# A change to a kernel

A Trainium2 kernel in Tile. Each change is traced through the code before it is run; then its result is given, and at the end why.

## The inputs

From the reference program:

~~~python
D_MODEL = 1024
BATCH = 1
SEQ = 1024
DEPTH = 1
N_ATTN_HEADS = 8
HEAD_DIM = 64
ATTN_WIDTH = N_ATTN_HEADS * HEAD_DIM
N_CONV_GROUPS = 8
CONV_GROUP_DIM = 64
CONV_WIDTH = N_CONV_GROUPS * CONV_GROUP_DIM
CONV_KSIZE = 3
D_FF = 2816
Q_BLOCK = 128
N_SUBLAYERS = 3
N_MOD = 3
EPS = 1e-6
FFN_RES_WEIGHT = 0.5
MIX_IN_WIDTH = 3 * CONV_WIDTH + 3 * ATTN_WIDTH + 2 * D_MODEL
kernel_name = "hybrid_shortconv_stickbreaking_macaron_block"
_drawn_inputs = setup_inputs
def setup_inputs(seed: int = 0) -> dict:
    key = jax.random.key(seed)
    ks = jax.random.split(key, 24)
    f32 = jnp.float32
    L, D = DEPTH, D_MODEL
    def nrm(k, shape, s):
        return jax.random.normal(k, shape, f32) * s
    return {
        "x": nrm(ks[0], (BATCH, SEQ, D), 1.0),
        "c": nrm(ks[1], (BATCH, D), 1.0),
        "w_ada": nrm(ks[2], (L, D, N_SUBLAYERS * N_MOD * D), 0.5 * D ** -0.5),
        "b_ada": nrm(ks[3], (L, N_SUBLAYERS * N_MOD * D), 0.02),
        "norm1_g": 1.0 + nrm(ks[4], (L, D), 0.02),
        "ffn1_w_gu": nrm(ks[5], (L, D, 2 * D_FF), D ** -0.5),
        "ffn1_w_down": nrm(ks[6], (L, D_FF, D), D_FF ** -0.5),
        "norm2_g": 1.0 + nrm(ks[7], (L, D), 0.02),
        "w_mix_in": nrm(ks[8], (L, D, MIX_IN_WIDTH), D ** -0.5),
        "b_merge": nrm(ks[9], (L, 2, D), 0.02),
        "conv_w": nrm(ks[10], (L, CONV_KSIZE, CONV_WIDTH), CONV_KSIZE ** -0.5),
        "w_conv_out": nrm(ks[11], (L, CONV_WIDTH, D), CONV_WIDTH ** -0.5),
        "w_attn_out": nrm(ks[12], (L, ATTN_WIDTH, D), ATTN_WIDTH ** -0.5),
        "w_out": nrm(ks[13], (L, D, D), D ** -0.5),
        "norm3_g": 1.0 + nrm(ks[14], (L, D), 0.02),
        "ffn2_w_gu": nrm(ks[15], (L, D, 2 * D_FF), D ** -0.5),
        "ffn2_w_down": nrm(ks[16], (L, D_FF, D), D_FF ** -0.5),
        "final_g": 1.0 + nrm(ks[17], (D,), 0.02),
    }
def setup_inputs(seed=0):
    import zlib
    import numpy as np
    out = dict(_drawn_inputs(seed))
    spreads = {}
    factors = {'norm1_g': 8.0,
     'norm2_g': 7.217,
     'b_merge': 8.0,
     'norm3_g': 64.0,
     'final_g': 8.093,
     'w_attn_out': 3.04}
    for name, (base, spread) in spreads.items():
        noise = np.random.default_rng([zlib.crc32(name.encode()), seed]).standard_normal(out[name].shape)
        drawn = base * np.exp(spread * noise) if base else spread * noise
        out[name] = __import__('jax').numpy.asarray(drawn.astype(out[name].dtype))
    for name, factor in factors.items():
        out[name] = (out[name] * factor).astype(out[name].dtype)
    return out
~~~

## The kernel

This version passes the check below.

~~~python
from contextlib import ExitStack
import concourse.bass as bass
import concourse.tile as tile
from concourse import mybir
from concourse._compat import with_exitstack
F32 = mybir.dt.float32
F32R = mybir.dt.float32r
AF = mybir.ActivationFunctionType
ALU = mybir.AluOpType
P = 128
T = 1024
D = 1024
KT = D // P
HALF = 512
NF = 22
NH = 8
EPS = 1e-6
C_BADA, C_N1, C_N2, C_N3, C_FG, C_BM, C_CW, C_END = 0, 72, 80, 88, 96, 104, 120, 132
BANKS = {"za": 3, "fb": 2, "dn": 2, "st": 1}
PAGES = {"R": 8, "U": 16, "H": 8, "X": 4, "WR": 3, "WS": 7}
BLOCKS = ("B11", "B21", "T2", "T1", "T3", "B22", "T4")
SLOT = {"B11": 0, "B21": 1, "B22": 2, "T1": 3, "T2": 4, "T3": 5, "T4": 6}
PAIRS = [(f, f + 1) for f in range(2, NF, 2)]
GROUPS_DN = ((0, 1, 2, 3), (4, 5, 6), (7, 8, 9))
GROUPS = (((0, 3), (1, 2)), ((4,), (5,), (6,), (7,)))
LAG = 2
LEAD = 0.2
CHUNK = 4
PRE = 6
FILL0 = 0.9
FILL = 0.74
GLAG = 8
LASTO = 4
LASTC = (512, 768, 1024)
PEST = 4
XK = 6
LNEXP = "natural_log_exp_and_others"
def hcols(h):
    return slice(h * HALF, (h + 1) * HALF)
@with_exitstack
def block_kernel(
    ctx: ExitStack,
    tc: tile.TileContext,
    xT: bass.AP,
    c_row: bass.AP,
    vecs: bass.AP,
    w_ada: bass.AP,
    w_gu1: bass.AP,
    w_dc1: bass.AP,
    w_ds1: bass.AP,
    w_mix: bass.AP,
    w_v: bass.AP,
    w_co: bass.AP,
    w_ao: bass.AP,
    w_o: bass.AP,
    w_gu2: bass.AP,
    w_dc2: bass.AP,
    w_ds2: bass.AP,
    outT: bass.AP,
):
    nc = tc.nc
    dma = nc.sync.dma_start
    act = nc.scalar.activation
    cp = ctx.enter_context(tc.tile_pool(name="cp", bufs=1))
    big = ctx.enter_context(tc.tile_pool(name="big", bufs=8))
    tp = ctx.enter_context(tc.tile_pool(name="tp", bufs=2))
    ps = ctx.enter_context(tc.tile_pool(name="ps", bufs=1, space=bass.MemoryType.PSUM))
    dram = ctx.enter_context(tc.tile_pool(name="dram", bufs=1, space=bass.MemoryType.DRAM))
    def page(tag, name, dt=F32):
        return big.tile([P, T], dt, tag=tag, bufs=PAGES[tag], name=name)
    def bank(tag, name):
        return ps.tile([P, HALF], F32, tag=tag, bufs=BANKS[tag], name=name)
    def tmp(tag, name, dt=F32):
        return tp.tile([P, HALF], dt, tag=tag, bufs=2, name=name)
    def split(raw, name, tag="WS", lo=nc.vector, behind=None):
        wh = page(tag, f"{name}h", F32R)
        wl = page(tag, f"{name}l", F32R)
        with tc.issue_after(behind) if behind else ExitStack():
            nc.scalar.copy(out=wh, in_=raw)
            lo.tensor_tensor(out=wl, in0=raw, in1=wh.bitcast(F32), op=ALU.subtract)
        return wh, wl
    def load_split(src, name, tag="WS"):
        raw = page("WR", f"{name}r")
        dma(out=raw, in_=src)
        return split(raw, name, tag)
    def halves(pg, w=HALF):
        return pg[:, :w], pg[:, w:2 * w]
    def put_split(hi, lo, src):
        nc.scalar.copy(out=hi, in_=src)
        nc.vector.tensor_tensor(out=lo, in0=src, in1=hi.bitcast(F32), op=ALU.subtract)
    class Whole:
        def __init__(self, hi, lo):
            self.hi, self.lo = hi, lo
        def at(self, c):
            return self.hi[:, c], self.lo[:, c]
    class Halves:
        def __init__(self, tag, name):
            self.pages = [None, None]
            self.tag, self.name = tag, name
        def new(self, h):
            tag = self.tag[h] if isinstance(self.tag, tuple) else self.tag
            self.pages[h] = page(tag, f"{self.name}{h}", F32R)
            return halves(self.pages[h])
        def at(self, c):
            h, o = divmod(c.start, HALF)
            w = c.stop - c.start
            hi, lo = halves(self.pages[h])
            return hi[:, o:o + w], lo[:, o:o + w]
    def prod(out, terms, first=True, last=True, more=False):
        n = len(terms)
        for i, (l, r) in enumerate(terms):
            mm = nc.tensor.matmul(out, l, r, start=first and not more and i == 0, stop=last and i == n - 1,
                                  skip_group_check=more)
        return mm.ins
    def steps(out, ts):
        for i in range(0, len(ts), CHUNK):
            prod(out, ts[i:i + CHUNK], i == 0, i + CHUNK >= len(ts))
            yield
    def term(whl, idx, u, cols):
        hi, lo = whl
        uh, ul = u.at(cols)
        w = slice(idx * P, (idx + 1) * P)
        return [(hi[:, w], uh), (hi[:, w], ul), (lo[:, w], uh)]
    def terms(whl, idx, us, cols):
        return [t for kt, u in enumerate(us) for t in term(whl, idx + kt, u, cols)]
    act_last = {}
    def act_table(name, after):
        with tc.issue_after(after):
            return nc.scalar.preload_act_table_set(name).ins
    nc.scalar.preload_act_table(AF.Silu)
    R = []
    acc = page("WS", "acc_a")
    cb = page("WS", "cb")
    vec = cp.tile([P, C_END], F32, name="vec")
    crow = page("WS", "crow")[0:1, :]
    dma(out=crow, in_=c_row)
    for kt in range(KT):
        r = page("R", f"x{kt}")
        dma(out=r[:, :HALF], in_=xT[kt, :, :HALF])
        R.append(r)
    dma(out=vec, in_=vecs)
    ident = cp.tile([P, P], F32, name="ident")
    nc.gpsimd.memset(ident, 1.0)
    nc.gpsimd.affine_select(out=ident, in_=ident, pattern=[[-1, P]], compare_op=ALU.is_equal,
                            fill=0.0, base=0, channel_multiplier=1)
    mask1 = cp.tile([P, P], F32, name="mask1")
    nc.gpsimd.memset(mask1, 0.0)
    nc.gpsimd.affine_select(out=mask1, in_=mask1, pattern=[[-1, P]], compare_op=ALU.is_gt,
                            fill=1.0, base=0, channel_multiplier=1)
    onesd = cp.tile([P, P], F32, name="onesd")
    nc.gpsimd.memset(onesd, 1.0 / D)
    ones1 = cp.tile([1, P], F32, name="ones1")
    nc.gpsimd.memset(ones1, 1.0)
    epsb = cp.tile([P, 1], F32, name="epsb")
    nc.gpsimd.memset(epsb, EPS)
    mods = [cp.tile([P, KT], F32, name=f"mod{m}") for m in range(9)]
    def ada_block(m, nb, tag, behind=None):
        w = page(tag, f"wa{m}_{nb}")
        act_last["ada"] = dma(out=w, in_=w_ada[m * KT + nb]).ins
        with tc.issue_after(behind) if behind else ExitStack():
            nc.vector.scalar_tensor_tensor(out=w, in0=w, scalar=1.0, in1=cb, op0=ALU.mult, op1=ALU.mult,
                                           accum_out=mods[m][:, nb:nb + 1])
    def ada_bias(m, c=slice(0, KT)):
        nc.vector.tensor_add(out=mods[m][:, c], in0=mods[m][:, c],
                             in1=vec[:, C_BADA + 8 * m + c.start:C_BADA + 8 * m + c.stop])
    def scale_gain(a, m, gcol, c=slice(0, KT)):
        nc.vector.scalar_tensor_tensor(out=a[:, c], in0=mods[m][:, c], scalar=1.0,
                                       in1=vec[:, gcol + c.start:gcol + c.stop], op0=ALU.add, op1=ALU.mult)
    gain = [cp.tile([P, KT], F32, name=f"gain{s}") for s in range(3)]
    def ada(m, tag):
        for nb in range(KT):
            ada_block(m, nb, tag)
        ada_bias(m)
        if m % 3 == 1:
            scale_gain(gain[m // 3], m, (C_N1, C_N2, C_N3)[m // 3])
        if m in (2, 8):
            nc.vector.tensor_scalar_mul(out=mods[m], in0=mods[m], scalar1=0.5)
    def ssq(acc, kt, c, nm, add=nc.vector, first=0):
        if kt == first:
            act(out=acc[:, c], in_=R[kt][:, c], func=AF.Square)
        else:
            s = tmp("sg", f"sq{nm}")
            act_last["ssq"] = act(out=s, in_=R[kt][:, c], func=AF.Square).ins
            add.tensor_tensor(out=acc[:, c], in0=acc[:, c], in1=s, op=ALU.add)
    def mean(acc, c, nm):
        v = bank("st", f"nv{nm}")[:, :c.stop - c.start]
        prod(v, [(onesd, acc[:, c])])
        return v
    def rstd(v, nm, w=HALF):
        y = tmp("ot", f"ny{nm}")[:, :w]
        a = tmp("ah", f"na{nm}")[:, :w]
        if "lnexp" not in act_last or act_last["lnexp"][0] is not act_last["silu"]:
            act_last["lnexp"] = (act_last["silu"], act_table(LNEXP, act_last["silu"]))
        with tc.issue_after(act_last["lnexp"][1]):
            act(out=a, in_=v, func=AF.Ln, bias=epsb, scale=1.0)
            act_last["rstd"] = act(out=y, in_=a, func=AF.Exp, scale=-0.5).ins
        nc.vector.scalar_tensor_tensor(out=a, in0=v, scalar=EPS, in1=y, op0=ALU.add, op1=ALU.mult)
        nc.vector.scalar_tensor_tensor(out=a, in0=a, scalar=-0.5, in1=y, op0=ALU.mult, op1=ALU.mult)
        nc.vector.scalar_tensor_tensor(out=y, in0=a, scalar=1.5, in1=y, op0=ALU.add, op1=ALU.mult)
        return y
    def modulate(dst, y, h, kt, a, b, lo_eng=None, behind=None):
        t = R[kt][:, hcols(h)]
        with tc.issue_after(behind) if behind else ExitStack():
            act_last["mod"] = nc.vector.scalar_tensor_tensor(out=t, in0=t, scalar=a[:, kt:kt + 1], in1=y,
                                                             op0=ALU.mult, op1=ALU.mult).ins
        hi, lo = dst.new(h)
        bias = b[:, kt:kt + 1]
        hi_ins = act(out=hi, in_=t, func=AF.Identity, bias=bias, scale=1.0).ins
        if lo_eng:
            act(out=t, in_=t, func=AF.Identity, bias=bias, scale=1.0)
            lo_eng.tensor_tensor(out=lo, in0=t, in1=hi.bitcast(F32), op=ALU.subtract)
        else:
            lo_ins = nc.vector.scalar_tensor_tensor(out=lo, in0=t, scalar=bias, in1=hi.bitcast(F32),
                                                    op0=ALU.add, op1=ALU.subtract).ins
            if h == 0 and kt == 1:
                act_last["hi"], act_last["lo"] = hi_ins, lo_ins
            return lo_ins
    def modulate_all(u, y, h, a, b):
        los = []
        for kt in range(KT):
            los.append(modulate(u[kt], y, h, kt, a, b, None, los[kt - 2] if kt >= 2 else None))
    def diff(eng, out, a, b):
        eng.tensor_tensor(out=out, in0=a, in1=b, op=ALU.subtract)
    def strassen(w1, w2, n, B, nm, sink):
        w = n * P
        (a11f, a12f), (a21f, a22f) = halves(w1, w), halves(w2, w)
        def part(name, src):
            hi, lo = halves(page("WS", f"{nm}{name}", F32R), w)
            put_split(hi, lo, src)
            return hi, lo
        a11 = part("a", a11f)
        s3f = tmp("al", f"{nm}s3")[:, :w]
        diff(nc.gpsimd, s3f, a11f, a21f)
        nc.gpsimd.tensor_tensor(out=a21f, in0=a21f, in1=a22f, op=ALU.add)
        diff(nc.gpsimd, a11f, a21f, a11f)
        a12 = part("d", a12f)
        s2 = part("b", a11f)
        diff(nc.gpsimd, a12f, a12f, a11f)
        s1 = part("e", a21f)
        s3 = part("c", s3f)
        s4 = part("g", a12f)
        a22 = part("f", a22f)
        def mm(b, a, block, more=False):
            hi, lo = a
            ts = []
            for k, (uh, ul) in enumerate(B[block]):
                c = slice(k * P, (k + 1) * P)
                ts += [(hi[:, c], uh), (hi[:, c], ul), (lo[:, c], uh)]
            prod(b, ts, more=more)
        def out(tag, b):
            t = tmp(tag, f"{nm}{tag}")
            nc.scalar.copy(out=t, in_=b)
            return t
        x, y, z = (bank(t, f"{nm}{t}") for t in ("za", "fb", "dn"))
        mm(x, a11, "B11")
        u1 = out("ot", x)
        mm(y, a12, "B21")
        sink("11", u1, y)
        mm(x, s2, "T2", True)
        u2 = out("ah", x)
        mm(z, s1, "T1")
        p5 = out("ot", z)
        mm(x, s3, "T3", True)
        sink("22", p5, x)
        mm(z, s4, "B22", True)
        sink("12", u2, z)
        mm(x, a22, "T4", True)
        sink("21", None, x)
    class Operand:
        def __init__(self, nm, tags, first=("U", "X")):
            self.nm, self.tags = nm, tags
            self.u = [Halves(first if kt < 4 else "U", f"{nm}u{kt}") for kt in range(KT)]
        def sums(self, b=None, hs=()):
            n = KT // 2
            self.B = {k: [] for k in BLOCKS}
            self.f = {}
            for kt in range(KT):
                for h in hs:
                    t = R[kt][:, hcols(h)]
                    act(out=t, in_=t, func=AF.Identity, bias=b[:, kt:kt + 1], scale=1.0)
            for j in range(n):
                for k, kt, h in (("B11", j, 0), ("B21", j + n, 0), ("B22", j + n, 1)):
                    self.B[k].append(halves(self.u[kt].pages[h]))
                (f11, f12), (f21, f22) = halves(R[j]), halves(R[j + n])
                diff(nc.vector, f11, f12, f11)
                diff(nc.vector, f12, f22, f12)
                diff(nc.vector, f22, f22, f11)
                diff(nc.vector, f21, f21, f22)
                for k, f in (("T1", f11), ("T3", f12), ("T2", f22), ("T4", f21)):
                    self.f[k, j] = f
        def split(self, *blocks):
            for k in blocks:
                for j in range(KT // 2):
                    t = halves(page(self.tags[k], f"{self.nm}{k}{j}", F32R))
                    put_split(*t, self.f[k, j])
                    self.B[k].append(t)
    class Ffn:
        def __init__(self, w_gu, w_dc, w_ds, gate, nm, ring, tags):
            self.w_gu, self.w_dc, self.w_ds, self.gate, self.nm, self.ring = w_gu, w_dc, w_ds, gate, nm, ring
            self.tags = {"B11": "U", "T2": "U", "B21": "U", "T3": tags, "T1": tags, "T4": "X", "B22": "U"}
            self.op = Operand(nm, self.tags)
            self.u = self.op.u
            self.w = {}
            self.hc = dram.tile([4, P, T], F32, name=f"{nm}hc_d")
            self.hd = dram.tile([len(PAIRS), 7, P, HALF], F32, name=f"{nm}hd_d")
        def load(self, f, tag="WS"):
            n = self.nm
            self.w[f] = (load_split(self.w_gu[f], f"{n}g{f}", tag), load_split(self.w_gu[NF + f], f"{n}u{f}", tag))
        def glu(self, f, h, bg, bu):
            n = self.nm
            s = tmp("sg", f"{n}sg{f}{h}")
            act_last["silu"] = act(out=s, in_=bg, func=AF.Silu).ins
            t = tmp("hf", f"{n}hf{f}{h}")
            nc.vector.tensor_mul(out=t, in0=s, in1=bu)
            dma(out=self.hc[f, :, hcols(h)], in_=t)
        def gu(self, f, h):
            n = self.nm
            bg = bank("za", f"{n}bg{f}{h}")
            bu = bank("fb", f"{n}bu{f}{h}")
            prod(bg, terms(self.w[f][0], 0, self.u, hcols(h)))
            prod(bu, terms(self.w[f][1], 0, self.u, hcols(h)))
            self.glu(f, h, bg, bu)
        def keep(self, p, ha, hb):
            n = self.nm
            (h11, h12), (h21, h22) = halves(ha), halves(hb)
            ta, tb = page(self.ring, f"{n}ta{p}"), page(self.ring, f"{n}tb{p}")
            (t1, t2), (t3, t4) = halves(ta), halves(tb)
            diff(nc.vector, t1, h12, h11)
            diff(nc.vector, t2, h22, t1)
            diff(nc.vector, t3, h22, h12)
            diff(nc.vector, t4, h21, t2)
            dma(out=self.hd[p, 0], in_=h11)
            for i, pg in ((1, hb), (3, ta), (5, tb)):
                dma(out=self.hd[p, i:i + 2].rearrange("b p c -> p b c"),
                      in_=pg.rearrange("p (b c) -> p b c", b=2))
        def pair(self, p):
            f1, f2 = PAIRS[p]
            n = self.nm
            g = {}
            def gate(i, a, b):
                t = g[i] = tmp("sg" if i[0] == i[1] else "hf", f"{n}g{i}{p}")
                if a is not None:
                    nc.vector.tensor_add(out=t, in0=a, in1=b)
                    b = t
                act_last["silu"] = act(out=t, in_=b, func=AF.Silu).ins
            ha, hb = page(self.ring, f"{n}ha{p}"), page(self.ring, f"{n}hb{p}")
            h = dict(zip(("11", "12", "21", "22"), halves(ha) + halves(hb)))
            def up(i, a, b):
                if a is None:
                    nc.vector.tensor_mul(out=h[i], in0=b, in1=g[i])
                    return
                nc.vector.tensor_add(out=h[i], in0=a, in1=b)
                nc.gpsimd.tensor_tensor(out=h[i], in0=h[i], in1=g[i], op=ALU.mult)
            for o, sink in ((0, gate), (NF, up)):
                w = []
                for f in (f1, f2):
                    w.append(page("WR", f"{n}w{o}_{f}"))
                    dma(out=w[-1], in_=self.w_gu[o + f])
                strassen(*w, KT // 2, self.op.B, f"{n}p{p}{o}", sink)
            self.keep(p, ha, hb)
        def down(self, src, done, keep=None, final=False):
            n = self.nm
            tags = dict(self.tags, T1="H", T3="H")
            off = 0
            for gi, ps_ in enumerate(GROUPS_DN):
                k = len(ps_)
                B = {}
                for b in BLOCKS:
                    B[b] = []
                    for p in ps_:
                        t = halves(page(tags[b], f"{n}{b}_{p}", F32R))
                        dma(out=t[1].bitcast(F32), in_=self.hd[p, SLOT[b]])
                        put_split(*t, t[1].bitcast(F32))
                        B[b].append(t)
                for q in range(KT // 2):
                    w = []
                    for dt in (2 * q, 2 * q + 1):
                        w.append(page("WR", f"{n}wd{gi}_{dt}"))
                        dma(out=w[-1][:, :2 * k * P], in_=self.w_ds[dt, :, off:off + 2 * k * P])
                    if gi == 0:
                        for dt in (2 * q, 2 * q + 1):
                            R[dt] = page("R", f"{n}r{dt}")
                            dma(out=R[dt], in_=src[dt])
                    def sink(i, a, b):
                        dt = 2 * q + int(i[0]) - 1
                        c = hcols(int(i[1]) - 1)
                        g = self.gate[:, dt:dt + 1]
                        if a is None:
                            nc.vector.scalar_tensor_tensor(out=R[dt][:, c], in0=b, scalar=g, in1=R[dt][:, c],
                                                           op0=ALU.mult, op1=ALU.add)
                            return
                        t = tmp("sg" if i[0] == i[1] else "hf", f"{n}d{gi}{q}{i}")
                        nc.vector.tensor_add(out=t, in0=a, in1=b)
                        act(out=t, in_=t, func=AF.Identity, scale=g)
                        nc.vector.tensor_tensor(out=R[dt][:, c], in0=R[dt][:, c], in1=t, op=ALU.add)
                    strassen(*w, k, B, f"{n}d{gi}{q}", sink)
                off += 2 * k * P
            hs = [Halves("U", f"{n}hc{f}") for f in range(2)]
            wd = [load_split(self.w_dc[f], f"{n}dc{f}") for f in range(2)]
            for h in range(2):
                for f in range(2):
                    hi, lo = hs[f].new(h)
                    dma(out=lo.bitcast(F32), in_=self.hc[f, :, hcols(h)])
                    put_split(hi, lo, lo.bitcast(F32))
            if final:
                sums = [page("X", f"{n}sum{i}") for i in range(2)]
            else:
                acc = page("WS", f"{n}acc")
            def tail(dt, c):
                ssq(acc, dt, c, f"{n}{dt}_{c.start}", nc.gpsimd)
            def tail_final(dt, c):
                i, first = divmod(dt, KT // 2)
                if first == 0:
                    act(out=sums[i][:, c], in_=R[dt][:, c], func=AF.Square)
                else:
                    q = page("H", f"{n}q{dt}_{c.start}")[:, :c.stop - c.start]
                    act(out=q, in_=R[dt][:, c], func=AF.Square)
                    (nc.gpsimd, nc.vector)[i].tensor_tensor(out=sums[i][:, c], in0=sums[i][:, c], in1=q,
                                                            op=ALU.add)
            spans = [hcols(0), hcols(1)]
            if final:
                spans[1:] = [slice(a, b) for a, b in zip(LASTC, LASTC[1:])]
            for h, c in enumerate(spans):
                for dt in range(KT):
                    b = bank(("dn", "fb")[dt % 2], f"{n}dn{dt}{h}")[:, :c.stop - c.start]
                    prod(b, [t for w, u in zip(wd, hs) for t in term(w, dt, u, c)])
                    nc.vector.scalar_tensor_tensor(out=R[dt][:, c], in0=b, scalar=self.gate[:, dt:dt + 1],
                                                   in1=R[dt][:, c], op0=ALU.mult, op1=ALU.add)
                    if keep is not None:
                        dma(out=keep[dt, :, c], in_=R[dt][:, c])
                    (tail_final if final else tail)(dt, c)
                if final:
                    v = bank("st", f"{n}v{h}")[:, :c.stop - c.start]
                    prod(v, [(onesd, a[:, c]) for a in sums])
                else:
                    v = mean(acc, c, f"{n}{h}")
                done(v, c)
    v0 = bank("st", "nva0")
    for kt in range(PEST):
        q = page("U", f"sqa{kt}0")[:, :HALF]
        act(out=q, in_=R[kt][:, :HALF], func=AF.Square)
        prod(v0, [(onesd, q)], kt == 0, False)
    for kt in range(PEST, KT):
        q = acc[:, :HALF] if kt == PEST else page("U", f"sqa{kt}0")[:, :HALF]
        act_last["ssq"] = act(out=q, in_=R[kt][:, :HALF], func=AF.Square).ins
        if kt > PEST:
            act_last["sum"] = nc.vector.tensor_tensor(out=acc[:, :HALF], in0=acc[:, :HALF], in1=q, op=ALU.add).ins
    prod(v0, [(onesd, acc[:, :HALF])], False, True)
    for h in range(2):
        b = bank("za", f"cb{h}")
        prod(b, [(ones1, crow[:, hcols(h)])])
        act_last["silu"] = act(out=cb[:, hcols(h)], in_=b, func=AF.Silu).ins
    with tc.issue_after(act_last["ssq"]):
        act_last["lnexp"] = (act_last["silu"], act_table(LNEXP, act_last["silu"]))
    with tc.high_priority(40):
        ys = [rstd(v0, "a0")]
    f1 = Ffn(w_gu1, w_dc1, w_ds1, mods[2], "f", "R", "H")
    u1 = f1.u
    tags = {("g", 0): "za", ("u", 0): "fb", ("g", 1): "za", ("u", 1): "fb", ("g", 2): "za", ("u", 2): "dn",
            ("g", 3): "dn"}
    b0 = {k: bank(t, f"s{k[0]}{k[1]}") for k, t in tags.items()}
    sw = {}
    for kt in range(KT):
        one = slice(kt, kt + 1)
        behind = act_last["mod"] if kt else act_last["sum"]
        ada_block(0, kt, "X", behind)
        ada_block(1, kt, "X", behind)
        raws = []
        if kt < 3:
            for k, first in (("g", 0), ("u", NF)):
                raws.append((k, page("WR", f"s{k}{kt}r")))
                dma(out=raws[-1][1], in_=w_gu1[first + kt])
        ada_bias(0, one)
        ada_bias(1, one)
        scale_gain(gain[0], 1, C_N1, one)
        modulate(u1[kt], ys[0], 0, kt, gain[0], mods[0], nc.gpsimd)
        for k, raw in raws:
            sw[k, kt] = split(raw, f"s{k}{kt}", "WS" if kt == 2 else "H", nc.vector if kt else nc.gpsimd,
                              act_last["mod"] if kt else act_last["rstd"])
        if kt == KT // 2:
            sw["g", 3] = load_split(w_gu1[3], "sg3", "U")
        if kt == XK:
            for k in range(KT):
                with tc.issue_after(act_last["ada"]):
                    dma(out=R[k][:, HALF:], in_=xT[k, :, HALF:])
                ssq(acc, k, hcols(1), f"a{k}1")
            with tc.high_priority(40):
                ys.append(rstd(mean(acc, hcols(1), "a1"), "a1"))
    sw["u", 3] = load_split(w_gu1[NF + 3], "su3", "U")
    modulate_all(u1, ys[1], 1, gain[0], mods[0])
    for kt in range(KT):
        for (w, f), b in b0.items():
            prod(b, term(sw[w, f], kt, u1[kt], hcols(0)), kt == 0, kt == KT - 1)
    for f in range(4):
        f1.w[f] = (sw["g", f], sw["u", f])
        if f == 3:
            with tc.issue_after(act_last["ada"]):
                b0["u", f] = bank("za", "su3")
                prod(b0["u", f], terms(sw["u", f], 0, u1, hcols(0)))
        f1.glu(f, 0, b0["g", f], b0["u", f])
    def final(v, c):
        w = c.stop - c.start
        y = rstd(v, f"fin{c.start}", w)
        for kt in range(0, KT, 2):
            fo = page("WS", f"fo{kt}_{c.start}")[:, :2 * w]
            for i in range(2):
                o = fo[:, i * w:(i + 1) * w]
                g = vec[:, C_FG + kt + i:C_FG + kt + i + 1]
                if kt == KT - 2 or kt == 2 and c.start == 0:
                    act(out=o, in_=R[kt + i][:, c], func=AF.Identity, scale=g)
                    nc.gpsimd.tensor_tensor(out=o, in0=o, in1=y, op=ALU.mult)
                else:
                    nc.vector.scalar_tensor_tensor(out=o, in0=R[kt + i][:, c], scalar=g, in1=y,
                                                   op0=ALU.mult, op1=ALU.mult)
            if kt == 0 and c.start:
                for i in range(2):
                    dma(out=outT[i, :, c], in_=fo[:, i * w:(i + 1) * w])
            else:
                dma(out=outT[kt:kt + 2, :, c].rearrange("k p c -> p k c"),
                    in_=fo.rearrange("p (k c) -> p k c", k=2))
    m2 = Operand("b", {"T2": "U", "T3": "H", "T1": "H", "T4": "R"})
    u2 = m2.u
    def norm2(v, c):
        h = c.start // HALF
        y = rstd(v, f"b{h}")
        modulate_all(u2, y, h, gain[1], mods[3])
    with tc.issue_after(act_last["ada"]):
        for f, h in ((3, 1), (0, 1), (1, 1), (2, 1)):
            f1.gu(f, h)
            if (f, h) == (1, 1):
                f1.op.sums(mods[0], (1,))
                f1.op.split("T2", "T1", "T3")
        f1.op.split("T4")
        for p in range(1, len(PAIRS)):
            f1.pair(p)
            if p < 8:
                ada(p + 1, "R")
            if p == 1:
                hp = [page("R", f"fh{f}") for f in PAIRS[0]]
                for i in range(2):
                    dma(out=hp[i], in_=f1.hc[2 + i])
                f1.keep(0, *hp)
        res_d = dram.tile([KT, P, T], F32, name="res_d")
        f1.down(xT, norm2, res_d)
    g_d = [dram.tile([KT, P, T], F32, name=f"g{ab}_d") for ab in "ab"]
    o_d = dram.tile([4, P, T], F32, name="o_d")
    v_d = dram.tile([8, P, T], F32, name="v_d")
    qk_d = dram.tile([4, 2, 2, P, T], F32, name="qk_d")
    cv_d = dram.tile([4, P, T], F32, name="cv_d")
    wv = [load_split(w_v[0], "wv0", "WS")]
    with tc.issue_after(act_last["hi"]), tc.issue_after(act_last["lo"]):
        for i in range(1, 4):
            wv.append(load_split(w_v[i], f"wv{i}", "WS" if i < 3 else "H"))
    for q in range(2):
        js = range(4 * q, 4 * q + 4)
        bs = [bank("za" if j % 4 < 2 else "fb", f"bv{j}") for j in js]
        for kt in range(KT):
            wh, wl = wv[kt // 2]
            wc = hcols(kt % 2)
            for j, b in zip(js, bs):
                uh, ul = u2[kt].at(slice(j * P, (j + 1) * P))
                prod(b, [(uh, wh[:, wc]), (uh, wl[:, wc]), (ul, wh[:, wc])],
                     kt == 0, kt == KT - 1)
        for j, b in zip(js, bs):
            v = page("H", f"V{j}", F32R)
            vv = v.rearrange("p (h s d) -> p h s d", h=NH, s=2)
            bb = b.rearrange("p (h d) -> p h d", h=NH)
            nc.scalar.copy(out=vv[:, :, 0, :], in_=bb)
            nc.vector.tensor_sub(out=vv[:, :, 1, :], in0=bb, in1=vv[:, :, 0, :].bitcast(F32))
            dma(out=v_d[j], in_=v.bitcast(F32))
        if q == 0:
            m2.sums(mods[3], (0, 1))
            m2.split("T2", "T1")
    m2.split("T3", "T4")
    def mix_pair(i1, i2, nm, sink):
        w = []
        for i in (i1, i2):
            w.append(page("WR", f"{nm}w{i}"))
            with tc.issue_after(act_last["hi"]):
                dma(out=w[-1], in_=w_mix[i])
        strassen(*w, KT // 2, m2.B, nm, sink)
    def sum_of(out, a, b):
        if a is None:
            nc.scalar.copy(out=out, in_=b)
        else:
            nc.vector.tensor_add(out=out, in0=a, in1=b)
    def tmp_of(i, nm):
        return tmp("sg" if i[0] == i[1] else "hf", f"{nm}{i}")
    def qk(p):
        def sink(i, a, b):
            t = b
            if a is not None:
                t = tmp_of(i, f"qk{p}")
                sum_of(t, a, b)
            pg = page("R", f"qk{p}{i}", F32R)
            put_split(*halves(pg), t)
            dma(out=qk_d[p, int(i[0]) - 1, int(i[1]) - 1], in_=pg.bitcast(F32))
        mix_pair(12 + p, 16 + p, f"qk{p}", sink)
    def conv(ft):
        xs, vt = {}, [page("R", f"cvv{ft + i}") for i in range(2)]
        def sink_x(i, a, b):
            xs[i] = tmp_of(i, f"xs{ft}")
            sum_of(xs[i], a, b)
        def block(i):
            return ft + int(i[0]) - 1, vt[int(i[0]) - 1], int(i[1]) - 1
        def sink_c(i, a, b):
            _, v, h = block(i)
            v = v[:, hcols(h)]
            if a is None:
                nc.vector.tensor_mul(out=v, in0=b, in1=xs[i])
                return
            sum_of(v, a, b)
            nc.gpsimd.tensor_tensor(out=v, in0=v, in1=xs[i], op=ALU.mult)
        def sink_b(i, a, b):
            f, v, h = block(i)
            y = tmp_of(i, f"cy{ft}")
            o = h * HALF
            sum_of(y, a, b)
            t = page("R", f"ct{ft}{i}")[:, :HALF]
            for d in range(3):
                w = vec[:, C_CW + 4 * (2 - d) + f:C_CW + 4 * (2 - d) + f + 1]
                if d == 0:
                    nc.vector.tensor_scalar_mul(out=t, in0=v[:, hcols(h)], scalar1=w)
                else:
                    s = d if h == 0 else 0
                    nc.vector.scalar_tensor_tensor(out=t[:, s:], in0=v[:, o + s - d:o + HALF - d], scalar=w,
                                                   in1=t[:, s:], op0=ALU.mult, op1=ALU.add)
            nc.gpsimd.tensor_tensor(out=y, in0=y, in1=t, op=ALU.mult)
            dma(out=cv_d[f, :, hcols(h)], in_=y)
        for first, sink in ((8, sink_x), (4, sink_c), (0, sink_b)):
            mix_pair(first + ft, first + ft + 1, f"cv{first}{ft}", sink)
    def sigmoid(**kw):
        act_last["silu"] = act(func=AF.Sigmoid, **kw).ins
    for p in range(4):
        qk(p)
    for ft in (0, 2):
        conv(ft)
    rows64 = (slice(0, 64), slice(64, 128))
    V, Q, KA, KB = {}, {}, {}, {}
    def load_head(hd):
        p, e = divmod(hd, 2)
        tag = "R"
        q, k = page(tag, f"Q{hd}", F32R), page(tag, f"KA{hd}", F32R)
        v = page(tag, f"V_{hd}", F32R)
        s = rows64[e]
        def load(out, i, s, part):
            dma(out=out.bitcast(F32).rearrange("p (h c) -> p h c", h=2),
                in_=qk_d[p, i, :, s, hcols(part)].rearrange("h p c -> p h c"))
        load(q[s], 0, s, 0)
        load(k[s], 1, s, 0)
        load(q[rows64[1 - e]], 0, s, 1)
        load(k[rows64[1 - e]], 1, s, 0)
        kb = KB[hd] = page(tag, f"KB{hd}", F32R)
        load(kb[s], 1, s, 1)
        load(kb[rows64[1 - e]], 1, s, 1)
        dma(out=v.bitcast(F32).rearrange("p (j c) -> p j c", j=8),
            in_=v_d[:, :, hd * P:(hd + 1) * P].rearrange("j p c -> p j c"))
        Q[hd], KA[hd], V[hd] = q, k, v
    def gate_fill(which, n):
        nm = f"g{'ab'[which]}{n}"
        wg = load_split(w_mix[24 + 8 * which + n], f"w{nm}", "U")
        yield
        for h in range(2):
            c = hcols(h)
            b = bank("fb", f"b{nm}{h}")
            yield from steps(b, terms(wg, 0, u2, c))
            g = tmp("sg", f"{nm}{h}")
            col = C_BM + 8 * which + n
            sigmoid(out=g, in_=b, bias=vec[:, col:col + 1])
            dma(out=g_d[which][n, :, c], in_=g)
    cv, wco = [], {}
    def ya_fill(n):
        if n == 0:
            for p in range(4):
                raw = page("WR", f"cr{p}")
                dma(out=raw, in_=cv_d[p])
                cv.append(Whole(*split(raw, f"c{p}", "U")))
        if n % 2 == 0:
            wco[0] = load_split(w_co[n // 2], f"wco{n}", "U")
        yield
        for h in range(2):
            c = hcols(h)
            ga = tmp("sg", f"ga{n}{h}")
            dma(out=ga, in_=g_d[0][n, :, c])
            b = bank("fb", f"bya{n}{h}")
            yield from steps(b, terms(wco[0], 4 * (n % 2), cv, c))
            ya = tmp("hf", f"ya{n}{h}")
            nc.vector.tensor_mul(out=ya, in0=ga, in1=b)
            dma(out=g_d[0][n, :, c], in_=ya)
    def chain(*gens):
        for g in gens:
            yield from g
    def step(g):
        return next(g, None)
    A = {}
    def rows(hd, idx):
        a = page("H" if idx[0] > 3 else "WS", f"a{hd}_{idx[0]}")
        r = page("WS", f"r{hd}_{idx[0]}")
        tot = 0
        for i in idx:
            W = P * (i + 1)
            A[hd, i] = (a, tot)
            for k0 in range(0, W, HALF):
                w = min(HALF, W - k0)
                b = bank("za", f"z{hd}_{i}_{k0}")[:, :w]
                lq = Q[hd][:, i * P:(i + 1) * P]
                diag = k0 + w == W
                act_last['att'] = prod(b, [(lq, KA[hd][:, k0:k0 + w]), (lq, KB[hd][:, k0:k0 + w])])
                sigmoid(out=r[:, tot + k0:tot + k0 + w], in_=b, scale=-0.125)
                sigmoid(out=a[:, tot + k0:tot + k0 + w], in_=b, scale=0.125)
                if diag:
                    d = slice(tot + W - P, tot + W)
                    nc.vector.tensor_tensor(out=r[:, d], in0=r[:, d], in1=mask1, op=ALU.max)
                    nc.gpsimd.affine_select(out=a[:, d], in_=a[:, d], pattern=[[-1, P]], compare_op=ALU.is_gt,
                                            fill=0.0, base=0, channel_multiplier=1)
                    c = r[:, tot:tot + W][:, ::-1]
                    nc.vector.tensor_tensor_scan(out=c, data0=c, data1=c, initial=1.0, op0=ALU.mult,
                                                 op1=ALU.bypass)
                    c = a[:, tot:tot + W - 1]
                    nc.vector.tensor_tensor(out=c, in0=c, in1=r[:, tot + 1:tot + W], op=ALU.mult)
                yield
            tot += W
    def av(hd, hf):
        nj = 4 * hf + 4
        o = bank("st", f"o{hd}{hf}")
        def weights(j):
            i0 = max(4 * hf, j)
            c = slice((i0 - 4 * hf) * P, HALF)
            w = HALF - c.start
            tb = bank("dn", f"t{hd}{hf}{j}")
            for i in range(i0, 4 * hf + 4):
                a, off = A[hd, i]
                act_last['att'] = nc.tensor.transpose(tb[:, (i - 4 * hf) * P:(i - 4 * hf + 1) * P],
                                    a[:, off + j * P:off + (j + 1) * P], ident).ins
            ah = tmp("ah", f"ah{hd}{hf}{j}", F32R)
            al = tmp("al", f"al{hd}{hf}{j}", F32R)
            nc.scalar.copy(out=ah[:, :w], in_=tb[:, c])
            nc.vector.tensor_sub(out=al[:, :w], in0=tb[:, c], in1=ah[:, :w].bitcast(F32))
            return j, c, ah[:, :w], al[:, :w]
        def values(j, c, ah, al):
            v = V[hd][:, j * P:(j + 1) * P]
            nc.tensor.matmul(o[:, c], v, ah, start=(j == 0), stop=False)
            act_last['att'] = nc.tensor.matmul(o[:, c], v, al, start=False, stop=(j == nj - 1)).ins
        ready = []
        for j in range(nj):
            ready.append(weights(j))
            yield
            if j >= LAG:
                values(*ready.pop(0))
                yield
        while ready:
            values(*ready.pop(0))
            yield
        s = rows64[hd % 2]
        ot = tmp("ot", f"ot{hd}{hf}")
        nc.scalar.copy(out=ot[s], in_=o[64:128])
        nc.vector.tensor_add(out=ot[s], in0=ot[s], in1=o[0:64])
        dma(out=o_d[hd // 2, s, hcols(hf)], in_=ot[s])
    load_head(0)
    gates = chain(*(gate_fill(i // KT, i % KT) for i in range(2 * KT)), *(ya_fill(n) for n in range(KT)))
    for _ in range(PRE):
        step(gates)
    att = []
    last = None
    acc = 0.0
    for hd in range(NH):
        for hf in range(2):
            if hf == 1 and hd < 7:
                load_head(hd + 1)
            x = chain(*(rows(hd, idx) for idx in GROUPS[hf]))
            nx = (4, 8)[hf]
            y = av(*last) if last else iter(())
            ny = (17, 9)[hf] if last else 0
            order = sorted([((k + 0.5) / nx, 0) for k in range(nx)]
                           + [(LEAD + (1 - LEAD) * (k + 0.5) / ny, 1) for k in range(ny)])
            for _, which in order:
                step((x, y)[which])
                att.append(act_last['att'])
                acc += (FILL0, FILL)[hd > 0]
                while acc >= 1:
                    acc -= 1
                    with tc.issue_after(att[max(0, len(att) - GLAG)]):
                        step(gates)
            for _ in x: pass
            for _ in y: pass
            last = (hd, hf)
    for _ in av(7, 1):
        with tc.issue_after(att[-1]):
            step(gates)
    for _ in gates:
        pass
    oh = []
    for p in range(4):
        raw = page("WR", f"or{p}")
        dma(out=raw, in_=o_d[p])
        oh.append(Whole(*split(raw, f"o{p}", "H")))
    mo = Operand("m", {"T2": "H", "T1": "H", "T3": "X", "T4": "R"}, ("U", "U"))
    mg = mo.u
    for n in range(KT):
        R[n] = page("R", f"mr{n}")
        if n % 2 == 0:
            wao = load_split(w_ao[n // 2], f"wao{n}", "X")
        for h in range(2):
            c = hcols(h)
            hi, lo = mg[n].new(h)
            dma(out=lo.bitcast(F32), in_=g_d[1][n, :, c])
            dma(out=hi.bitcast(F32), in_=g_d[0][n, :, c])
            b = bank(("za", "fb")[h], f"byb{n}{h}")
            prod(b, terms(wao, 4 * (n % 2), oh, c))
            m = R[n][:, c]
            nc.vector.tensor_mul(out=m, in0=lo.bitcast(F32), in1=b)
            nc.vector.tensor_tensor(out=m, in0=m, in1=hi.bitcast(F32), op=ALU.add)
            put_split(hi, lo, m)
    mo.sums()
    mo.split("T2", "T1", "T3", "T4")
    def residual(kts):
        for kt in kts:
            R[kt] = page("R", f"res{kt}")
            dma(out=R[kt], in_=res_d[kt])
    residual(range(KT - LASTO))
    acc3 = page("WS", "acc3")
    res2_d = dram.tile([KT, P, T], F32, name="res2_d")
    def out_sum(n, h, b):
        c = hcols(h)
        nc.vector.scalar_tensor_tensor(out=R[n][:, c], in0=b, scalar=mods[5][:, n:n + 1], in1=R[n][:, c],
                                       op0=ALU.mult, op1=ALU.add)
        dma(out=res2_d[n, :, c], in_=R[n][:, c])
        ssq(acc3, n, c, f"c{n}{h}", nc.gpsimd, h)
    def out_half(n, h, wo):
        b = bank("fb", f"bo{n}{h}")
        prod(b, terms(wo, 0, mg, hcols(h)))
        out_sum(n, h, b)
    def out_pair(n):
        w = []
        for i in (n, n + 1):
            w.append(page("WR", f"wo{i}"))
            dma(out=w[-1], in_=w_o[i])
        def sink(i, a, b):
            if a is not None:
                t = tmp("sg" if i[0] == i[1] else "hf", f"bo{n}{i}")
                nc.vector.tensor_add(out=t, in0=a, in1=b)
                b = t
            out_sum(n + int(i[0]) - 1, int(i[1]) - 1, b)
        strassen(*w, KT // 2, mo.B, f"bo{n}", sink)
    f2 = Ffn(w_gu2, w_dc2, w_ds2, mods[8], "s", "R", "H")
    def norm3(v, c):
        h = c.start // HALF
        y = rstd(v, f"c{h}")
        modulate_all(f2.u, y, h, gain[2], mods[6])
    for n in range(0, KT - LASTO, 2):
        out_pair(n)
    residual(range(KT - LASTO, KT))
    wos = [load_split(w_o[n], f"wo{n}", "WS" if n >= KT - 3 else "X") for n in range(KT - LASTO, KT)]
    f2.load(1, "H")
    f2.load(0, "H")
    for h in range(2):
        for i in range(LASTO):
            out_half(KT - LASTO + i, h, wos[i])
        norm3(mean(acc3, hcols(h), f"c{h}"), hcols(h))
    b0 = {(w, f): bank("za" if w == "g" else "fb", f"t{w}{f}") for f in (1, 0) for w in "gu"}
    for kt in range(KT):
        for (w, f), b in b0.items():
            prod(b, term(f2.w[f][w == "u"], kt, f2.u[kt], hcols(0)), kt == 0, kt == KT - 1)
    for f in (1, 0):
        f2.glu(f, 0, b0["g", f], b0["u", f])
    for f in (1, 0):
        f2.gu(f, 1)
    f2.op.sums(mods[6], (0, 1))
    f2.op.split("T2", "T1", "T3")
    f2.op.split("T4")
    for p in range(len(PAIRS)):
        f2.pair(p)
    f2.down(res2_d, final, final=True)
def layout(inputs):
    import numpy as np
    g = {k: np.asarray(v) for k, v in inputs.items()}
    def cols(v):
        return np.ascontiguousarray(v.reshape(-1, P).T)
    def tiles(w):
        k, n = w.shape
        return np.ascontiguousarray(w.reshape(k // P, P, n // P, P).transpose(2, 1, 0, 3)).reshape(n // P, P, k)
    def half_tiles(w):
        return np.ascontiguousarray(
            w.reshape(4, P, 4, 2, P).transpose(2, 1, 3, 0, 4)).reshape(4, P, 1024)
    def down(w):
        t = w.reshape(NF, P, KT, P)
        order = [PAIRS[p][i] for ps in GROUPS_DN for i in range(2) for p in ps]
        s = t[order].transpose(2, 1, 0, 3).reshape(KT, P, len(order) * P)
        return np.ascontiguousarray(w.reshape(NF, P, D)[:2]), np.ascontiguousarray(s)
    dc1, ds1 = down(g["ffn1_w_down"][0])
    dc2, ds2 = down(g["ffn2_w_down"][0])
    vecs = np.concatenate([cols(g["b_ada"][0]), cols(g["norm1_g"][0]), cols(g["norm2_g"][0]),
                           cols(g["norm3_g"][0]), cols(g["final_g"]), cols(g["b_merge"][0]),
                           cols(g["conv_w"][0])], axis=1)
    wm = g["w_mix_in"][0]
    return [
        ("xT", np.ascontiguousarray(g["x"][0].T).reshape(KT, P, T)),
        ("c_row", g["c"]),
        ("vecs", np.ascontiguousarray(vecs)),
        ("w_ada", np.ascontiguousarray(g["w_ada"][0].T).reshape(9 * KT, P, D)),
        ("w_gu1", tiles(g["ffn1_w_gu"][0])),
        ("w_dc1", dc1),
        ("w_ds1", ds1),
        ("w_mix", tiles(wm)),
        ("w_v", np.ascontiguousarray(
            wm[:, 2560:3072].reshape(4, 2, P, 512).transpose(0, 2, 1, 3)).reshape(4, P, 1024)),
        ("w_co", half_tiles(g["w_conv_out"][0])),
        ("w_ao", half_tiles(g["w_attn_out"][0])),
        ("w_o", tiles(g["w_out"][0])),
        ("w_gu2", tiles(g["ffn2_w_gu"][0])),
        ("w_dc2", dc2),
        ("w_ds2", ds2),
    ]
def kernel(**inputs):
    import numpy as _np
    import concourse.bacc as _bacc
    import concourse.tile as _tile
    from concourse import mybir as _mybir
    from concourse.bass_utils import run_bass_kernel_spmd as _run
    nc = _bacc.Bacc("TRN2", target_bir_lowering=False, num_devices=1)
    arrays, args = {}, []
    for name, a in layout(inputs):
        arrays[f"in_{name}_dram"] = a
        args.append(nc.dram_tensor(f"in_{name}_dram", a.shape, _mybir.dt.from_np(a.dtype), kind="ExternalInput").ap())
    args.append(nc.dram_tensor("out_0_dram", (KT, P, T), F32, kind="ExternalOutput").ap())
    with _tile.TileContext(nc, schedule_with_timeline_sim=True) as tc:
        block_kernel(tc, *args)
    r = _run(nc, [arrays], core_ids=[0])
    got = _np.asarray(r.results[0]["out_0_dram"]).reshape(D, T)
    return _np.ascontiguousarray(got.T).reshape(1, T, D)
~~~

## The check

Each version is built for the chip and then run in the instruction-level simulator with its race detector on. The run must end, and the outputs must be finite and agree with the reference within bounds. A version can fail by a data race, a semaphore race, a deadlock, NaN or inf, wrong values, a read of memory that it has not written, or a refusal by the build. The simulator fills memory that was never written with NaN and refuses most reads of bytes that still belong to an earlier tile. Tile gives a tile its slot at its first write; tiles of one tag take their slots in the order in which the code first writes them, while other ready work may be reordered; a deadlock over slots is found when the kernel is built.

## Change 1, to the kernel above

~~~diff
--- before.py
+++ after.py
@@ -30,7 +30,7 @@
 FILL0 = 0.9
 FILL = 0.74
 GLAG = 8
-LASTO = 4
+LASTO = 2
 LASTC = (512, 768, 1024)
 PEST = 4
 XK = 6
@@ -175,8 +175,8 @@
             scale_gain(gain[m // 3], m, (C_N1, C_N2, C_N3)[m // 3])
         if m in (2, 8):
             nc.vector.tensor_scalar_mul(out=mods[m], in0=mods[m], scalar1=0.5)
-    def ssq(acc, kt, c, nm, add=nc.vector, first=0):
-        if kt == first:
+    def ssq(acc, kt, c, nm, add=nc.vector):
+        if kt == 0:
             act(out=acc[:, c], in_=R[kt][:, c], func=AF.Square)
         else:
             s = tmp("sg", f"sq{nm}")
@@ -812,12 +812,13 @@
             nc.vector.tensor_tensor(out=m, in0=m, in1=hi.bitcast(F32), op=ALU.add)
             put_split(hi, lo, m)
     mo.sums()
-    mo.split("T2", "T1", "T3", "T4")
-    def residual(kts):
+    def residual(*kts):
         for kt in kts:
             R[kt] = page("R", f"res{kt}")
             dma(out=R[kt], in_=res_d[kt])
-    residual(range(KT - LASTO))
+    mo.split("T1", "T3")
+    residual(0, 1)
+    mo.split("T2", "T4")
     acc3 = page("WS", "acc3")
     res2_d = dram.tile([KT, P, T], F32, name="res2_d")
     def out_sum(n, h, b):
@@ -825,7 +826,7 @@
         nc.vector.scalar_tensor_tensor(out=R[n][:, c], in0=b, scalar=mods[5][:, n:n + 1], in1=R[n][:, c],
                                        op0=ALU.mult, op1=ALU.add)
         dma(out=res2_d[n, :, c], in_=R[n][:, c])
-        ssq(acc3, n, c, f"c{n}{h}", nc.gpsimd, h)
+        ssq(acc3, n, c, f"c{n}{h}", nc.gpsimd)
     def out_half(n, h, wo):
         b = bank("fb", f"bo{n}{h}")
         prod(b, terms(wo, 0, mg, hcols(h)))
@@ -847,10 +848,15 @@
         h = c.start // HALF
         y = rstd(v, f"c{h}")
         modulate_all(f2.u, y, h, gain[2], mods[6])
-    for n in range(0, KT - LASTO, 2):
+    for n in range(LASTO):
+        wo = load_split(w_o[n], f"wo{n}")
+        for h in range(2):
+            out_half(n, h, wo)
+    residual(2, 3)
+    for n in range(LASTO, KT - LASTO, 2):
         out_pair(n)
-    residual(range(KT - LASTO, KT))
-    wos = [load_split(w_o[n], f"wo{n}", "WS" if n >= KT - 3 else "X") for n in range(KT - LASTO, KT)]
+        residual(n + 2, n + 3)
+    wos = [load_split(w_o[n], f"wo{n}") for n in range(KT - LASTO, KT)]
     f2.load(1, "H")
     f2.load(0, "H")
     for h in range(2):
~~~

### Trace

1. The diff, in order.
   - `LASTO` goes from 4 to 2. It bounds the `out_pair` loop, `wos` and the last `out_half` calls.
   - `ssq` loses `first`; the plain Square now happens at `kt == 0`.
   - `residual` takes `*kts`. The mix-out split becomes `"T1","T3"`, then `residual(0, 1)`, then `"T2","T4"`. Tags are H, X, R.
   - `out_sum` calls `ssq` without `h`. Buffer `acc3`.
   - Columns 0 and 1 are done by `load_split` into WS plus `out_half`. Then comes `residual(2, 3)`, pairs at n = 2 and 4 with `residual(n + 2, n + 3)` after each, and `wos` all in WS.

2. `ssq` start. Does every half of `acc3` receive its plain Square before an add? The new loop runs `out_half(0, 0)`, `out_half(0, 1)`, `out_half(1, 0)`, `out_half(1, 1)`. At n = 0 both `acc3[:, 0:512]` and `acc3[:, 512:1024]` are written by Square with `kt == 0`. All later kt add through GpSimd onto written bytes. The old `first=h` was needed because a pair's sink emits "11", then "22", so half 1 started at kt 1; no pair now contains column 0. The other callers start at kt 0 too: `tail` and the XK loop. This closes.

3. Splits. Do T1 and T3 read sums that `residual(0, 1)` overwrites? `sums` stores `self.f["T1", j] = f11` and T3 = `f12`, both halves of the old tile `R[j]`, mr0 to mr3. T2 and T4 are halves of mr4 to mr7. Rebinding `R[0]` changes the Python list only; `self.f` keeps the old access patterns. res0 and res1 take R slots only after mr0 and mr1 have lost their last readers, the T1 and T3 splits, which come earlier in the code. T4 tiles 0 and 1 take the slots of mr2 and mr3; T4 tiles 2 and 3 take those of mr4 and mr5, whose readers are T2_0, T2_1, T4_0 and T4_1, all earlier. No circle here.

4. H and X. T1 plus T2 are 8 H pages, entered when the 8 `oh` pages end after the mix loop. T3 takes 4 X pages after the `wao` pages. The order within H changes, not the count. Closed.

5. WS, 7 slots. wo0 takes 2, then acc3, then wo1 2: 5. In `out_pair(2)` seven parts are wanted beside acc3, so 6 are free once wo0 and wo1 end. The seventh part, "f", takes the slot of "a" after `mm(x, a11, "B11")`, which needs only part "a". Later `wos` adds 4 pages beside acc3. Closed.

6. R, 8 slots, by hand from the end of the split.
   - res0, res1: 2 slots. They live until `norm3` modulates `R[kt]` in place.
   - bT4_0 to bT4_3 of `mo`: 4 slots. They live until the last `mm(x, a22, "T4", True)` of the last `out_pair`.
   - `residual(2, 3)`: res2, res3, 2 slots, also live until `norm3`. The total is 8, with mr0 to mr7 all gone.
   - `out_pair(2)` updates `R[2]` and `R[3]`, both present. Its T4 product does not end the T4 pages, since n = 4 follows: `range(2, 6, 2)` gives 2, 4.
   - `residual(4, 5)`: res4 would be the ninth live R page.

   Which page can make room for res4? Res0 to res3 need `norm3`, which needs `mean(acc3, ...)` over all columns. The T4 pages need the T4 product of `out_pair(4)`.

7. Can that T4 product run before res4 is loaded? The code of `strassen` at n = 4: `sink("11", u1, y)`, `mm(x, s3, "T3", True)`, `sink("22", p5, x)`, later `mm(x, a22, "T4", True)`. Both "22" and the T4 product use bank x, so the T4 matmuls must follow the `tensor_add` of sink "22" that reads x.

   That `tensor_add` writes `t = tmp("sg" ...)`, as "22" has equal digits. The sg tag has `bufs=2`. The first four sg first writes in code order at n = 4 are:
   - t of "11", from y and u1;
   - s of `ssq(acc3, 4, ...)`, the Square of `R[4][:, c]`;
   - t of "22";
   - s of `ssq(acc3, 5, ...)`.

   Tiles of a tag get their first writes in that order. The second one reads `R[4]`, produced by `scalar_tensor_tensor(out=R[n][:, c], ... in1=R[n][:, c])`, which reads res4 after its DMA. So t of "22" cannot be written before res4 has a slot.

8. Could slots alone, without the ordering, let t of "22" through? Under the stated ordering of a tag's first writes, no: s of kt 4 must have its slot first, and its write waits for res4. In addition, t of "11" keeps its sg slot until the same `scalar_tensor_tensor` on `R[4]` has read it.

9. The circle closes: res4's load waits for a T4 page; the T4 pages wait for the T4 product of `out_pair(4)`; that product waits for the read of x by sink "22"; that read waits for its sg tile; the sg tile comes after the Square of `R[4]`; that Square waits for res4. In the old order, residuals 4 to 7 were loaded after the last `out_pair`, and only 0 to 3 were live beside T4, exactly 8.

10. Remaining places. `wos` has 2 entries, indices 6 and 7, matching `wos[i]` for i below 2. The calls `f2.load(1, "H")` and `f2.load(0, "H")` want 8 H pages after the last pair. The `residual(6, 7)` load would follow the T4 release. New operands keep engine and memory kinds: GpSimd adds touch SBUF only and bank reads are on VectorE or ScalarE. Nothing else fails earlier, since reading and splitting sums precede the knot.

11. Forecast: the sums, the accumulator start and the WS count hold, but the ninth R page is asked for by a pair that itself must finish to release one. It depends on slot counts and code order rather than on timing, so it holds on every schedule, and the build should find the cycle over slots.

Verdict before the run: it deadlocks (chance of passing: 4 in 100).

### Result

The version deadlocked.

~~~text
DeadlockException: Deadlock detected!
Tile res4_11414 (needed by I-11415, InstDMACopy from kernel.py::818) is waiting for a slot of tag 'R' of pool 'big' (bufs=8); all of that tag's slots are held by mT40_11117, mT41_11120, mT42_11123, mT43_11126, res0_11101, res1_11103, res2_11261, res3_11263.
Tile sp00d_12123 (needed by I-12124, InstTensorCopy from kernel.py::89) is waiting for a slot of tag 'WS' of pool 'big' (bufs=7); all of that tag's slots are held by acc3_11129, bo4f_11445, sp00a_12116, wo6h_11573, wo6l_11574, wo7h_11579, wo7l_11580.
Tile sw22_3_12248 (needed by I-12249, InstDMACopy from kernel.py::358) is waiting for a slot of tag 'WR' of pool 'big' (bufs=3); all of that tag's slots are held by sw0_2_12112, sw0_3_12114, sw22_2_12246.
Tile bo61_11709 (needed by I-11710, InstMatmult from kernel.py::112) is waiting for a slot of tag 'fb' of pool 'ps' (bufs=2); all of that tag's slots are held by bo60_11607, bo70_11637.
If the tiles on a line above must be live at the same time, raise bufs= for their tag or give some of them another tag.
  line 932, in kernel: with _tile.TileContext(nc, schedule_with_timeline_sim=True) as tc:
~~~

## Trying a fix

Step 9 found this circle: res4 waits for R, whose eight slots hold mT40 to mT43 and res0 to res3. The WS, WR and fb lines follow from it. Finished columns 0 and 1 are already stored in res2_d, so their pages can end and be reloaded after the pairs.

~~~diff
--- before.py
+++ after.py
@@ -813,8 +813,8 @@
             put_split(hi, lo, m)
     mo.sums()
-    def residual(*kts):
+    def residual(*kts, src=res_d):
         for kt in kts:
             R[kt] = page("R", f"res{kt}")
-            dma(out=R[kt], in_=res_d[kt])
+            dma(out=R[kt], in_=src[kt])
     mo.split("T1", "T3")
     residual(0, 1)
@@ -857,4 +857,5 @@
         out_pair(n)
         residual(n + 2, n + 3)
+    residual(0, 1, src=res2_d)
     wos = [load_split(w_o[n], f"wo{n}") for n in range(KT - LASTO, KT)]
     f2.load(1, "H")
~~~

Columns 0 and 1 now leave R after their store and Square, so res4 and res5 fit: four T4 pages plus res2 to res5 make 8. After the last pair, res6, res7 and the two reloads take the four T4 slots, again 8. The reloads read both stored halves of res2_d, an order Tile must keep through DRAM, as it does for res_d. A later WS fault could still be hidden, but its counts look sound. Chance of passing: 88 in 100.

The patched version passed the check.

The run confirms the count: with `res0` and `res1` ended early, the build finds no cycle over slots and the outputs agree; it was not run on a chip. No WS fault was hidden. The patch cures the fault and keeps every line of the change except the signature of `residual`, which gains `src`. It gives up keeping columns 0 and 1 in SBUF: two pages are loaded again, and their part of `norm3` must wait for those loads. No other printed place needs mending.

## Why change 1 failed

The rule comes from the message: a tile waits while every slot of its tag is held. The bank x and "sg" link of steps 7 to 9 follows from the code and the first-write rule; the message does not name it. Before the change, no pair updated a column whose residual was loaded between the pairs: `residual(range(KT - LASTO))` stood ahead of them all and the rest came after the last one.

On a chip. The build stops while the instructions are being ordered, so no program exists and nothing reaches a chip.

The trace in hindsight. The forecast was right, for the real cause. The count in step 6 decided it, and steps 7 to 9 supply the closing link, sound by the code.

Step 6 is false in "They live until `norm3` modulates": `f2.op.sums(mods[6], (0, 1))` and the following `f2.op.split` calls still read `R`, so the pages live longer; the circle is unaffected. Step 6 also misnames the T4 pages as `bT4_0` to `bT4_3`: `mo` is `Operand("m", ...)`, so their names begin with `m`.

The patched version still loads `wos` into WS and passes, which settles that WS growth is not the root. The failing run does not test the `acc3` start of step 2; the patched version keeps that line and passes.

To carry over. When a change moves a tile's first write ahead of other work, count that tag's live tiles at that write. For each holder, find its last reader, later in-place reads included, and ask whether that reader needs the new tile, directly or through another tag's slots and order of first writes.
